# Second-layer MLP: block-product weight sums moved from VectorE to DRAM tiles built by DMA during the first layer's MLP

A Trainium2 kernel in Tile, reviewed for correctness before it was run.

## The reference

~~~python
import jax
import jax.numpy as jnp
from jax import lax
import numpy as np
D_MODEL = 1024
BATCH = 1
SEQ = 128
DEPTH = 2
DEC_BATCH = 1
DEC_SEQ = 512
PAST_LEN = 128
N_GROUPS = 4
GROUP_W = D_MODEL // N_GROUPS
HEAD_DIM = 64
CONV_CH = GROUP_W
CONV_WIDTH = 3
SGU_W = GROUP_W
SGU_HEADS = SGU_W // HEAD_DIM
CHUNK = 128
MLA_HEADS = 4
MLA_NOPE = 64
MLA_ROPE = 32
MLA_V = GROUP_W // MLA_HEADS
MLA_Q_LORA = D_MODEL // 4
MLA_KV_LORA = D_MODEL // 8
SWA_HEADS = GROUP_W // HEAD_DIM
SWA_KV_HEADS = 2
SWA_GROUP = SWA_HEADS // SWA_KV_HEADS
SWA_WINDOW = 128
SWA_BLOCK = 128
Q_BLOCK = 128
MLP_HIDDEN = 4 * D_MODEL
GRID_W = 64
ROPE_THETA = 10000.0
EPS = 1e-6
N_MOD = 6
IN_COLS = 3 * CONV_CH + 2 * SGU_W + MLA_Q_LORA + MLA_KV_LORA + MLA_ROPE + (SWA_HEADS + 2 * SWA_KV_HEADS) * HEAD_DIM
MLA_SCALE = (MLA_NOPE + MLA_ROPE) ** -0.5
SWA_SCALE = HEAD_DIM ** -0.5
NEG_INF = -1e30
kernel_name = 'hybrid_flow_prefix_step'
def rmsnorm(x, g):
    xf = x.astype(jnp.float32)
    y = xf * lax.rsqrt(jnp.mean(xf * xf, axis=-1, keepdims=True) + EPS)
    return (y * g.astype(jnp.float32)).astype(x.dtype)
def axial_rope_tables(n_tokens, rot_dim, dtype):
    rows = n_tokens // GRID_W
    row = jnp.repeat(jnp.arange(rows, dtype=jnp.float32), GRID_W)
    col = jnp.tile(jnp.arange(GRID_W, dtype=jnp.float32), rows)
    half = rot_dim // 2
    inv_freq = ROPE_THETA ** (-jnp.arange(0, half, 2, dtype=jnp.float32) / half)
    ang_r = row[:, None] * inv_freq[None, :]
    ang_c = col[:, None] * inv_freq[None, :]
    ang = jnp.concatenate([ang_r, ang_r, ang_c, ang_c], axis=-1)
    return jnp.cos(ang).astype(dtype), jnp.sin(ang).astype(dtype)
def apply_axial_rope(x, cos, sin):
    bshape = (cos.shape[0],) + (1,) * (x.ndim - 3) + (cos.shape[1],)
    cos = cos.reshape(bshape)
    sin = sin.reshape(bshape)
    x1, x2, x3, x4 = jnp.split(x, 4, axis=-1)
    rot = jnp.concatenate([-x2, x1, -x4, x3], axis=-1)
    return x * cos + rot * sin
def split_in_proj(z):
    sizes = (CONV_CH, CONV_CH, CONV_CH, 2 * SGU_W, MLA_Q_LORA, MLA_KV_LORA, MLA_ROPE,
             SWA_HEADS * HEAD_DIM, SWA_KV_HEADS * HEAD_DIM, SWA_KV_HEADS * HEAD_DIM)
    parts = []
    start = 0
    for size in sizes:
        parts.append(z[..., start:start + size])
        start += size
    return parts
def dwconv_centred(x, w):
    return lax.conv_general_dilated(
        x, w[:, None, :].astype(x.dtype), window_strides=(1,),
        padding=((CONV_WIDTH // 2, CONV_WIDTH // 2),),
        dimension_numbers=('NWC', 'WIO', 'NWC'), feature_group_count=x.shape[-1])
def chunk_sgu(uv, norm_g, w_s, b_s):
    z = jax.nn.gelu(uv)
    u, v = jnp.split(z, 2, axis=-1)
    v = rmsnorm(v, norm_g)
    bsz, n, _ = v.shape
    vh = v.reshape(bsz, n // CHUNK, CHUNK, SGU_HEADS, HEAD_DIM)
    sv = jnp.einsum('hpq,bcqhd->bcphd', w_s, vh) + b_s.T[None, None, :, :, None]
    return u * sv.reshape(bsz, n, SGU_W)
def mla_expand(c_kv, k_pe, w_kv_up):
    bsz, n, _ = c_kv.shape
    kv = (c_kv @ w_kv_up).reshape(bsz, n, MLA_HEADS, MLA_NOPE + MLA_V)
    k_nope, v = kv[..., :MLA_NOPE], kv[..., MLA_NOPE:]
    k_rope = jnp.broadcast_to(k_pe[:, :, None, :], (bsz, n, MLA_HEADS, MLA_ROPE))
    return jnp.concatenate([k_nope, k_rope], axis=-1), v
def blocked_attention(q, k, v, scale):
    bsz, n_q, n_h, d_k = q.shape
    qb = q.reshape(bsz, n_q // Q_BLOCK, Q_BLOCK, n_h, d_k).transpose(1, 0, 2, 3, 4)
    kf = k.astype(jnp.float32)
    def one_block(q_blk):
        s = jnp.einsum('bqhd,bkhd->bhqk', q_blk.astype(jnp.float32), kf) * scale
        p = jax.nn.softmax(s, axis=-1)
        return jnp.einsum('bhqk,bkhd->bqhd', p.astype(v.dtype), v)
    out = lax.map(one_block, qb)
    return out.transpose(1, 0, 2, 3, 4).reshape(bsz, n_q, n_h, v.shape[-1])
def sink_column(sink, like):
    col = sink.astype(jnp.float32).reshape(SWA_KV_HEADS, SWA_GROUP)[:, :, None, None]
    return jnp.broadcast_to(col, like.shape[:-1] + (1,))
def gqa_sink_blocked(q, k, v, sink):
    bsz, n_q = q.shape[:2]
    qb = q.reshape(bsz, n_q // Q_BLOCK, Q_BLOCK, SWA_KV_HEADS, SWA_GROUP, HEAD_DIM).transpose(1, 0, 2, 3, 4, 5)
    kf = k.astype(jnp.float32)
    def one_block(q_blk):
        s = jnp.einsum('bqngd,bsnd->bngqs', q_blk.astype(jnp.float32), kf) * SWA_SCALE
        p = jax.nn.softmax(jnp.concatenate([s, sink_column(sink, s)], axis=-1), axis=-1)[..., :-1]
        return jnp.einsum('bngqs,bsnd->bqngd', p.astype(v.dtype), v)
    out = lax.map(one_block, qb)
    return out.transpose(1, 0, 2, 3, 4, 5).reshape(bsz, n_q, SWA_HEADS * HEAD_DIM)
def banded_sink_attention(q, k, v, k_ctx, v_ctx, sink):
    bsz, n = q.shape[:2]
    nb = n // SWA_BLOCK
    qb = q.reshape(bsz, nb, SWA_BLOCK, SWA_KV_HEADS, SWA_GROUP, HEAD_DIM).astype(jnp.float32)
    def band(t):
        tb = t.reshape(bsz, nb, SWA_BLOCK, SWA_KV_HEADS, HEAD_DIM)
        zero = jnp.zeros_like(tb[:, :1])
        prev = jnp.concatenate([zero, tb[:, :-1]], axis=1)
        nxt = jnp.concatenate([tb[:, 1:], zero], axis=1)
        return jnp.concatenate([prev, tb, nxt], axis=2)
    k_band, v_band = band(k), band(v)
    blk = jnp.arange(nb)[:, None] * SWA_BLOCK
    q_pos = blk + jnp.arange(SWA_BLOCK)[None, :]
    k_pos = blk - SWA_BLOCK + jnp.arange(3 * SWA_BLOCK)[None, :]
    kp = k_pos[:, None, :]
    valid = (jnp.abs(q_pos[:, :, None] - kp) <= SWA_WINDOW) & (kp >= 0) & (kp < n)
    s_band = jnp.einsum('bcqngd,bcknd->bcngqk', qb, k_band.astype(jnp.float32)) * SWA_SCALE
    s_band = jnp.where(valid[None, :, None, None, :, :], s_band, NEG_INF)
    s_ctx = jnp.einsum('bcqngd,bsnd->bcngqs', qb, k_ctx.astype(jnp.float32)) * SWA_SCALE
    logits = jnp.concatenate([s_band, s_ctx, sink_column(sink, s_band)], axis=-1)
    p = jax.nn.softmax(logits, axis=-1).astype(v.dtype)
    n_band = 3 * SWA_BLOCK
    out = (jnp.einsum('bcngqk,bcknd->bcqngd', p[..., :n_band], v_band)
           + jnp.einsum('bcngqs,bsnd->bcqngd', p[..., n_band:-1], v_ctx))
    return out.reshape(bsz, n, SWA_HEADS * HEAD_DIM)
def mixer_front(h, p):
    bsz, n, _ = h.shape
    z = h @ p['w_in']
    a_b, a_c, a_x, sgu_uv, cq, ckv, k_pe, sq, sk, sv = split_in_proj(z)
    y_conv = a_b * dwconv_centred(a_c * a_x, p['conv_w'])
    y_sgu = chunk_sgu(sgu_uv, p['sgu_norm'], p['sgu_w'], p['sgu_b'])
    q_mla = (rmsnorm(cq, p['q_norm']) @ p['w_q_up']).reshape(bsz, n, MLA_HEADS, MLA_NOPE + MLA_ROPE)
    c_kv = rmsnorm(ckv, p['kv_norm'])
    q_swa = sq.reshape(bsz, n, SWA_KV_HEADS, SWA_GROUP, HEAD_DIM)
    k_swa = sk.reshape(bsz, n, SWA_KV_HEADS, HEAD_DIM)
    v_swa = sv.reshape(bsz, n, SWA_KV_HEADS, HEAD_DIM)
    return y_conv, y_sgu, q_mla, c_kv, k_pe, q_swa, k_swa, v_swa
def mix_context(h, p):
    bsz, n, _ = h.shape
    y_conv, y_sgu, q_mla, c_kv, k_pe, q_swa, k_swa, v_swa = mixer_front(h, p)
    k_mla, v_mla = mla_expand(c_kv, k_pe, p['w_kv_up'])
    y_mla = blocked_attention(q_mla, k_mla, v_mla, MLA_SCALE).reshape(bsz, n, MLA_HEADS * MLA_V)
    y_swa = gqa_sink_blocked(q_swa, k_swa, v_swa, p['sink'])
    y = jnp.concatenate([y_conv, y_sgu, y_mla, y_swa], axis=-1) @ p['w_out']
    return y, (c_kv, k_pe, k_swa, v_swa)
def mix_latent(h, p, ckv_ctx, kpe_ctx, k_ctx, v_ctx):
    bsz, n, _ = h.shape
    y_conv, y_sgu, q_mla, c_kv, k_pe, q_swa, k_swa, v_swa = mixer_front(h, p)
    cos_m, sin_m = axial_rope_tables(n, MLA_ROPE, h.dtype)
    q_mla = jnp.concatenate([q_mla[..., :MLA_NOPE], apply_axial_rope(q_mla[..., MLA_NOPE:], cos_m, sin_m)], axis=-1)
    k_lat, v_lat = mla_expand(c_kv, apply_axial_rope(k_pe, cos_m, sin_m), p['w_kv_up'])
    k_cm, v_cm = mla_expand(ckv_ctx, kpe_ctx, p['w_kv_up'])
    y_mla = blocked_attention(q_mla, jnp.concatenate([k_lat, k_cm], axis=1),
                              jnp.concatenate([v_lat, v_cm], axis=1), MLA_SCALE).reshape(bsz, n, MLA_HEADS * MLA_V)
    cos_s, sin_s = axial_rope_tables(n, HEAD_DIM, h.dtype)
    y_swa = banded_sink_attention(apply_axial_rope(q_swa, cos_s, sin_s), apply_axial_rope(k_swa, cos_s, sin_s),
                                  v_swa, k_ctx, v_ctx, p['sink'])
    return jnp.concatenate([y_conv, y_sgu, y_mla, y_swa], axis=-1) @ p['w_out']
def squared_relu_mlp(h, w1, w2):
    return jnp.square(jax.nn.relu(h @ w1)) @ w2
def modulate(x, g, shift, scale):
    return rmsnorm(x, g) * (1 + scale) + shift
def trunk_layer(x, mod, p, mix_fn):
    shift1, scale1, gate1, shift2, scale2, gate2 = jnp.split(mod, N_MOD, axis=-1)
    y, ctx_state = mix_fn(modulate(x, p['norm1'], shift1, scale1))
    x = x + gate1 * y
    x = x + gate2 * squared_relu_mlp(modulate(x, p['norm2'], shift2, scale2), p['w1'], p['w2'])
    return x, ctx_state
def setup_inputs(seed: int = 0) -> dict:
    key = jax.random.key(seed)
    ks = jax.random.split(key, 26)
    def nrm(k, shape, scale=1.0):
        return jax.random.normal(k, shape, dtype=jnp.float32) * scale
    def gain(k, shape):
        return 1.0 + 0.02 * jax.random.normal(k, shape, dtype=jnp.float32)
    return {
        'x_prompt': nrm(ks[0], (BATCH, SEQ, D_MODEL)),
        'x_sample': nrm(ks[1], (DEC_BATCH, DEC_SEQ, D_MODEL)),
        'cache_mla_ckv': nrm(ks[2], (DEC_BATCH, DEPTH, PAST_LEN, MLA_KV_LORA)),
        'cache_mla_kpe': nrm(ks[3], (DEC_BATCH, DEPTH, PAST_LEN, MLA_ROPE)),
        'cache_swa_k': nrm(ks[4], (DEC_BATCH, DEPTH, PAST_LEN, SWA_KV_HEADS, HEAD_DIM)),
        'cache_swa_v': nrm(ks[5], (DEC_BATCH, DEPTH, PAST_LEN, SWA_KV_HEADS, HEAD_DIM)),
        'c': nrm(ks[6], (DEC_BATCH, D_MODEL)),
        'c_ctx': nrm(ks[7], (D_MODEL,)),
        'w_ada': nrm(ks[8], (DEPTH, D_MODEL, N_MOD * D_MODEL), 0.5 * D_MODEL ** -0.5),
        'b_ada': nrm(ks[9], (DEPTH, N_MOD * D_MODEL), 0.01),
        'norm1': gain(ks[10], (DEPTH, D_MODEL)),
        'norm2': gain(ks[11], (DEPTH, D_MODEL)),
        'w_in': nrm(ks[12], (DEPTH, D_MODEL, IN_COLS), D_MODEL ** -0.5),
        'conv_w': nrm(ks[13], (DEPTH, CONV_WIDTH, CONV_CH), CONV_WIDTH ** -0.5),
        'sgu_norm': gain(ks[14], (DEPTH, SGU_W)),
        'sgu_w': nrm(ks[15], (DEPTH, SGU_HEADS, CHUNK, CHUNK), CHUNK ** -0.5),
        'sgu_b': nrm(ks[16], (DEPTH, SGU_HEADS, CHUNK), 0.02),
        'mla_q_norm': gain(ks[17], (DEPTH, MLA_Q_LORA)),
        'mla_w_q_up': nrm(ks[18], (DEPTH, MLA_Q_LORA, MLA_HEADS * (MLA_NOPE + MLA_ROPE)), MLA_Q_LORA ** -0.5),
        'mla_kv_norm': gain(ks[19], (DEPTH, MLA_KV_LORA)),
        'mla_w_kv_up': nrm(ks[20], (DEPTH, MLA_KV_LORA, MLA_HEADS * (MLA_NOPE + MLA_V)), MLA_KV_LORA ** -0.5),
        'swa_sink': nrm(ks[21], (DEPTH, SWA_HEADS)),
        'w_out': nrm(ks[22], (DEPTH, D_MODEL, D_MODEL), D_MODEL ** -0.5),
        'mlp_w1': nrm(ks[23], (DEPTH, D_MODEL, MLP_HIDDEN), D_MODEL ** -0.5),
        'mlp_w2': nrm(ks[24], (DEPTH, MLP_HIDDEN, D_MODEL), MLP_HIDDEN ** -0.5),
        'final_norm': gain(ks[25], (D_MODEL,)),
    }
def reference(x_prompt, x_sample, cache_mla_ckv, cache_mla_kpe, cache_swa_k, cache_swa_v, c, c_ctx,
              w_ada, b_ada, norm1, norm2, w_in, conv_w, sgu_norm, sgu_w, sgu_b, mla_q_norm, mla_w_q_up,
              mla_kv_norm, mla_w_kv_up, swa_sink, w_out, mlp_w1, mlp_w2, final_norm):
    xp = x_prompt
    xs = x_sample
    ckv_list, kpe_list, k_list, v_list = [], [], [], []
    for l in range(DEPTH):
        p = {'norm1': norm1[l], 'norm2': norm2[l], 'w_in': w_in[l], 'conv_w': conv_w[l],
             'sgu_norm': sgu_norm[l], 'sgu_w': sgu_w[l], 'sgu_b': sgu_b[l], 'q_norm': mla_q_norm[l],
             'w_q_up': mla_w_q_up[l], 'kv_norm': mla_kv_norm[l], 'w_kv_up': mla_w_kv_up[l],
             'sink': swa_sink[l], 'w_out': w_out[l], 'w1': mlp_w1[l], 'w2': mlp_w2[l]}
        mod_ctx = (jax.nn.silu(c_ctx) @ w_ada[l] + b_ada[l])[None, None, :]
        mod_lat = (jax.nn.silu(c) @ w_ada[l] + b_ada[l])[:, None, :]
        xp, (ckv_l, kpe_l, k_l, v_l) = trunk_layer(xp, mod_ctx, p, lambda h, p=p: mix_context(h, p))
        ckv_list.append(ckv_l)
        kpe_list.append(kpe_l)
        k_list.append(k_l)
        v_list.append(v_l)
        xs, _ = trunk_layer(
            xs, mod_lat, p,
            lambda h, p=p, l=l: (mix_latent(h, p, cache_mla_ckv[:, l], cache_mla_kpe[:, l],
                                            cache_swa_k[:, l], cache_swa_v[:, l]), None))
    y_prompt = rmsnorm(xp, final_norm)
    y_sample = rmsnorm(xs, final_norm)
    new_mla_ckv = jnp.stack(ckv_list, axis=1)
    new_mla_kpe = jnp.stack(kpe_list, axis=1)
    new_swa_k = jnp.stack(k_list, axis=1)
    new_swa_v = jnp.stack(v_list, axis=1)
    return (y_prompt, y_sample, new_mla_ckv, new_mla_kpe, new_swa_k, new_swa_v)
_drawn_inputs = setup_inputs
def setup_inputs(seed=0):
    import zlib
    import numpy as np
    out = dict(_drawn_inputs(seed))
    spreads = {}
    factors = {'cache_mla_ckv': 8.0,
     'cache_mla_kpe': 8.0,
     'cache_swa_k': 5.786,
     'cache_swa_v': 5.015,
     'norm1': 2.842,
     'norm2': 4.886,
     'sgu_norm': 29.5,
     'sgu_b': 28.47,
     'mla_q_norm': 8.0,
     'mla_kv_norm': 8.342,
     'swa_sink': 200.0,
     'final_norm': 20.691}
    for name, (base, spread) in spreads.items():
        noise = np.random.default_rng([zlib.crc32(name.encode()), seed]).standard_normal(out[name].shape)
        drawn = base * np.exp(spread * noise) if base else spread * noise
        out[name] = jnp.asarray(drawn.astype(out[name].dtype))
    for name, factor in factors.items():
        out[name] = (out[name] * factor).astype(out[name].dtype)
    return out
~~~

## The kernel before

This version passed the check below.

Parts that the change does not touch are left out, as marked.

~~~python
from contextlib import ExitStack
import numpy as np
import concourse.bass as bass
import concourse.tile as tile
from concourse import mybir
from concourse._compat import with_exitstack
from concourse.masks import make_identity
F32 = mybir.dt.float32
F32R = mybir.dt.float32r
BF16 = mybir.dt.bfloat16
AF = mybir.ActivationFunctionType
ALU = mybir.AluOpType
AX = mybir.AxisListType
PSUM = bass.MemoryType.PSUM
D = 1024
KT = 8
LAT = 512
CTX = 128
TOK = LAT + CTX
DEPTH = 2
HID = 4096
EPS = 1e-6
MLA_SCALE = 96 ** -0.5
SWA_SCALE = 0.125
GELU_C = 0.044715
K_FIRST = (0, 1, 2, 3, 6, 7, 4, 5)
K_PAIRS = (0, 4, 1, 5, 2, 6, 3, 7)
NB = 4
C1 = ((1, 1),)
C2 = ((1, 1, 0), (1, 0, 0), (1, 1, 0), (1, 0, 0), (1, 0, 0), (1, 0, 0), (1, 0, 0), (1, 0, 0), (0, 1, 0))
GELU_S = float(np.sqrt(2.0 / np.pi))
HALVES = ((0, 384), (384, 256))
HT = TOK // 2
REGIONS = (((0, 384, 0),), ((384, 128, 0), (512, 128, 1)))
U_SQ, U_SK, U_AC, U_AX, U_AB = 0, 2, 3, 5, 7
U_W1 = 9
U_W2 = 41
N_UNITS = 73
V_BADA, V_N1, V_N2, V_QN, V_CW, V_SB, V_END = 0, 48, 56, 64, 66, 72, 76
R_KV, R_SG, R_SINK, R_END = 0, 128, 384, 388
@with_exitstack
def step_kernel(ctx, tc, xT, wf, wt, wt3, wo1, wo2, wq, wkvs, wada, wnat, wnat2, vec, rows, fnorm, cvec, cache, kpec,
                masks, rope_s, rope_q, rope_k, o_y, o_ckv, o_kpe, o_k, o_v):
    nc = tc.nc
    const = ctx.enter_context(tc.tile_pool(name="const", bufs=1))
    pool_a = ctx.enter_context(tc.tile_pool(name="pa", bufs=12))
    pool_b = ctx.enter_context(tc.tile_pool(name="pb", bufs=6))
    pool_p = ctx.enter_context(tc.tile_pool(name="pp", bufs=5))
    rawp = ctx.enter_context(tc.tile_pool(name="raw", bufs=3))
    hlp = ctx.enter_context(tc.tile_pool(name="hl", bufs=4))
    t2 = ctx.enter_context(tc.tile_pool(name="t2", bufs=3))
    sm = ctx.enter_context(tc.tile_pool(name="sm", bufs=2))
    mm = ctx.enter_context(tc.tile_pool(name="mm", bufs=2, space=PSUM))
    fl = ctx.enter_context(tc.tile_pool(name="fl", bufs=2, space=PSUM))
    s2 = ctx.enter_context(tc.tile_pool(name="s2", bufs=2, space=PSUM))
    phase = {}
    def open_phase(name, **pools):
        phase["stack"] = ExitStack()
        for key, bufs in pools.items():
            phase[key] = phase["stack"].enter_context(
                tc.tile_pool(name=f"{key}_{name}", bufs=bufs, reuse_waits="tile"))
    def close_phase():
        phase.pop("stack").close()
    uid = [0]
    def nm(s):
        uid[0] += 1
        return f"{s}_{uid[0]}"
    turn = [0]
    def bank(s="bk", which=None):
        if which is None:
            which = turn[0]
            turn[0] ^= 1
        return (mm, fl)[which].tile([128, 512], F32, tag=("mm", "fl")[which], name=nm(s))
    def bank2(s="bk2"):
        return s2.tile([128, 2, 512], F32, tag="s2", name=nm(s))
    def ta(shape, s, dt=F32R):
        return pool_a.tile(shape, dt, tag="a", name=nm(s))
    def tb(shape, s, dt=F32R):
        return pool_b.tile(shape, dt, tag="b", name=nm(s))
    def tp(shape, s):
        return pool_p.tile(shape, F32, tag="p", name=nm(s))
    def tt(shape, s, dt=F32R):
        return phase["pt"].tile(shape, dt, tag="t", name=nm(s))
    def pair():
        return [ta([128, 2, TOK], "y") for _ in range(2)]
    def tmp2(shape, s):
        return t2.tile(shape, F32, tag="t2", name=nm(s))
    def f(ap):
        return ap.bitcast(F32)
    x = const.tile([128, KT, TOK], F32, name="x")
    cb = const.tile([128, 2, D], F32, name="cb")
    cs = const.tile([128, 2, KT], F32, name="cs")
    nc.sync.dma_start(out=cs, in_=cvec)
    vecs = []
    for l in range(DEPTH):
        vecs.append(const.tile([128, V_END], F32, name=f"vec{l}"))
    nc.sync.dma_start(out=vecs[0], in_=vec[0])
    for k in range(0, KT, 2):
        nc.scalar.dma_start(out=x[:, k:k + 2, :], in_=xT[:, k:k + 2, :])
    ident = const.tile([128, 128], F32, name="ident")
    make_identity(nc, ident)
    ones = const.tile([128, 1], F32, name="ones")
    nc.vector.memset(ones, 1.0)
    mhalf = const.tile([128, 8], F32, name="mhalf")
    nc.gpsimd.memset(mhalf, -0.5)
    fn = const.tile([128, KT], F32, name="fn")
    def late_consts():
        nc.sync.dma_start(out=vecs[1], in_=vec[1])
        nc.sync.dma_start(out=fn, in_=fnorm)
    ce = const.tile([128, 2, KT], F32, name="ce")
    nc.scalar.activation(ce, cs, AF.Exp, scale=-1.0)
# ... lines 112 to 123 left out
    modt = [const.tile([128, 2, 48], F32, name=f"mod{l}") for l in range(DEPTH)]
    mods = [[modt[l][:, g, :] for g in range(2)] for l in range(DEPTH)]
    gains = [[[const.tile([128, KT], F32, name=f"gain{l}{g}{n}") for n in range(2)] for g in range(2)]
             for l in range(DEPTH)]
    def ada_tile(l, ct, pool=None):
        raw = pool([128, D], "adaw", F32) if pool else rawp.tile([128, D], F32, tag="raw", name=nm("adaw"))
        nc.sync.dma_start(out=raw, in_=wada[l, ct])
        junk = bank2("junk").rearrange("p a b -> p (a b)")
        for g in range(2):
            nc.vector.tensor_tensor_reduce(
                out=raw if g else junk, in0=raw, in1=cb[:, g, :], op0=ALU.mult, op1=ALU.add, scale=1.0,
                scalar=vecs[l][:, V_BADA + ct:V_BADA + ct + 1], accum_out=mods[l][g][:, ct:ct + 1])
        v, k = divmod(ct, KT)
        if v in (1, 4):
            gain(l, v // 4, k, 1)
    def gain(l, n, k, w):
        base, c0 = (V_N1, V_N2)[n], (KT, 4 * KT)[n] + k
        for g in range(2):
            nc.vector.scalar_tensor_tensor(
                out=gains[l][g][n][:, k:k + w], in0=mods[l][g][:, c0:c0 + w], scalar=1.0,
                in1=vecs[l][:, base + k:base + k + w], op0=ALU.add, op1=ALU.mult)
    class AdaRows:
        def __init__(self, k0, nk):
            self.k0, self.nk = k0, nk
            self.ps = bank2("adar") if nk == 4 else bank("adar").rearrange("p (v n) -> p v n", v=2)
        def step(self, k, raw):
            w = 128 * self.nk
            for v in range(2):
                nc.tensor.matmul(self.ps[0:2, v, :], lhsT=cs[:, :, k], rhs=raw[:, w * v:w * v + w],
                                 start=(k == 0 and (v == 0 or self.nk == 4)),
                                 stop=(k == KT - 1 and (v == 1 or self.nk == 4)))
        def finish(self):
            k0, nk = self.k0, self.nk
            r = ta([128, 2, 128 * nk], "adas", F32)
            nc.scalar.copy(r[0:2], self.ps[0:2])
            pt = bank("adat")
            for v in range(2):
                for k in range(nk):
                    c0 = 2 * (nk * v + k)
                    nc.tensor.transpose(pt[:, c0:c0 + 2], r[0:2, v, 128 * k:128 * k + 128], ident[0:2, 0:2])
            for v in range(2):
                c0 = KT * v + k0
                nc.vector.tensor_tensor(
                    out=modt[0][:, :, c0:c0 + nk].rearrange("p g k -> p k g"),
                    in0=pt[:, 2 * nk * v:2 * nk * (v + 1)].rearrange("p (k g) -> p k g", g=2),
                    in1=vecs[0][:, V_BADA + c0:V_BADA + c0 + nk].unsqueeze(2).to_broadcast([128, nk, 2]), op=ALU.add)
            gain(0, 0, k0, nk)
    def ada_stream():
        for v in range(2, 6):
            for k in range(KT):
                yield 0, v * KT + k
        for ct in range(48):
            yield 1, ct
    ada_it = ada_stream()
    def ada_steps(n, pool=None):
        for _ in range(n):
            t = next(ada_it, None)
            if t is not None:
                ada_tile(*t, pool)
    def load_unit(src, n=1024, pool=False):
        raw = rawp.tile([128, 1024], F32, tag="raw", name=nm("raw"))
        nc.sync.dma_start(out=raw[:, :n], in_=src)
        hl = hlp.tile([128, 2, 1024], F32R, tag="hl", name=nm("hl"))
        nc.scalar.copy(hl[:, 0, :n], raw[:, :n])
        (nc.gpsimd if pool else nc.vector).tensor_sub(hl[:, 1, :n], raw[:, :n], f(hl[:, 0, :n]))
        return hl
    def transpose(out, src):
        nc.tensor.transpose(out, src, ident)
    def mm3(out, lhs, rhs, start, stop, more=False):
        nc.tensor.matmul(out, lhsT=lhs[0], rhs=rhs[0], start=start, stop=False, skip_group_check=more)
        nc.tensor.matmul(out, lhsT=lhs[0], rhs=rhs[1], start=False, stop=False, skip_group_check=more)
        nc.tensor.matmul(out, lhsT=lhs[1], rhs=rhs[0], start=False, stop=stop, skip_group_check=more)
    def split(h_out, l_out, src):
        nc.scalar.copy(h_out, src)
        nc.vector.tensor_sub(l_out, src, f(h_out))
    class Norm:
        def __init__(self):
            self.rb = None
            self.s = tp([128, TOK], "ss")
        def add(self, k, t0, n, pool=False):
            if k == 0:
                nc.scalar.activation(self.s[:, t0:t0 + n], x[:, k, t0:t0 + n], AF.Square)
                return
            sq = tmp2([128, 384], "sq")
            nc.scalar.activation(sq[:, :n], x[:, k, t0:t0 + n], AF.Square)
            (nc.gpsimd if pool else nc.vector).tensor_add(self.s[:, t0:t0 + n], self.s[:, t0:t0 + n], sq[:, :n])
        def start(self):
            for k in range(KT):
                for t0, n in HALVES:
                    self.add(k, t0, n)
            self.rb = tp([128, TOK], "rbs")
            for half in range(2):
# ... lines 216 to 218 left out
        def rstd(self, half):
# ... lines 220 to 226 left out
            st = sm.tile([128, 2, 4], F32, tag="nst", name=nm("nst"))
            nc.vector.tensor_scalar(out=st[:, 0, :nt], in0=ps[:, :nt], scalar1=1.0 / D, scalar2=EPS,
                                    op0=ALU.mult, op1=ALU.add)
            nc.gpsimd.tensor_tensor(out=st[:, 1, :nt], in0=st[:, 0, :nt], in1=mhalf[:, :nt], op=ALU.pow)
            for i in range(nt):
                nc.tensor.matmul(rb[:, 128 * i:128 * (i + 1)],
                                 lhsT=st[:, 1, i:i + 1].to_broadcast([128, 128]), rhs=ident,
                                 start=True, stop=True)
            return rb
    def first_modulate():
        h = [ta([128, 2, TOK], "h") for _ in range(KT)]
# ... lines 238 to 241 left out
        for k in range(KT):
            raw = (tb if k % 2 == 0 or k >= 6 else tt)([128, D], "adan", F32)
            nc.sync.dma_start(out=raw, in_=wnat[k])
            ar.step(k, raw)
        ts = [None] * KT
        for i in range(3):
# ... lines 248 to 257 left out
        for k in range(0, KT, 2):
            raw = tb([128, 2, 512], "adan", F32)
            nc.sync.dma_start(out=raw, in_=wnat2[:, k:k + 2, :])
            for i in range(2):
                ar.step(k + i, raw[:, i, :])
        ar.finish()
        for k in K_FIRST:
# ... lines 265 to 270 left out
        late_consts()
        return h
    class Modulate:
        def __init__(self, norm, l, which):
            self.norm, self.l, self.which, self.sh = norm, l, which, (0, 24)[which]
            self.h, self.rb = [None] * KT, [None] * 2
            self.hf = None
        def step(self, half, k):
            if half == 0:
                self.h[k] = ta([128, 2, TOK], "h")
# ... lines 281 to 289 left out
            for t0, n, g in REGIONS[half]:
# ... lines 291 to 293 left out
                nc.scalar.activation(hh, t[:, o:o + n], AF.Identity, bias=shift)
                if self.hf is not None:
                    nc.scalar.activation(self.hf[k % 4][:, k // 4, t0:t0 + n], t[:, o:o + n], AF.Identity,
                                         bias=shift)
                nc.vector.scalar_tensor_tensor(
                    out=self.h[k][:, 1, t0:t0 + n], in0=t[:, o:o + n], scalar=shift,
                    in1=f(hh), op0=ALU.add, op1=ALU.subtract)
    class Final:
        def __init__(self, norm):
            self.norm, self.rb, self.h = norm, [None] * 2, None
        def step(self, half, k):
            t0, n = HALVES[half]
            if k == 0:
# ... lines 307 to 311 left out
            if k % 2:
                (nc.sync if k % 4 == 1 else nc.scalar).dma_start(out=o_y[:, k - 1:k + 1, t0:t0 + n],
                                                                 in_=self.y[:, :, :n])
    class Blocks(Modulate):
# ... lines 316 to 318 left out
        def sums(self, s):
# ... lines 320 to 322 left out
            if s % 2 == 0:
                t3 = phase["me"].tile([128, 2, 2, HT], F32R, tag="t3", bufs=1, name=nm("t3")) if s else \
# ... lines 325 to 336 left out
            nc.vector.tensor_sub(b21, b21, t2_)
            for k, src in (("t2", t2_), ("t3", t3), ("t1", b12), ("t4", b21)):
                split(op[k][s][:, 0, :], op[k][s][:, 1, :], src)
    def act(h, k, t0, n):
        return h[k][:, 0, t0:t0 + n], h[k][:, 1, t0:t0 + n]
    def gate_add(ps, m, half, l, gate, norm):
        b0 = HALVES[half][0]
        for t0, n, g in REGIONS[half]:
            nc.vector.scalar_tensor_tensor(
                out=x[:, m, t0:t0 + n], in0=ps[:, t0 - b0:t0 - b0 + n],
                scalar=mods[l][g][:, gate + m:gate + m + 1], in1=x[:, m, t0:t0 + n],
                op0=ALU.mult, op1=ALU.add)
        if norm is not None:
            norm.add(m, *HALVES[half], m < 6)
    def layer(l, h, next_norm, nxt):
        vl = vecs[l]
        lay = phase["lay"]
        wide = tt([128, 768], "wide", F32)
        nc.sync.dma_start(out=wide, in_=masks)
        msk = lay.tile([128, 768], BF16, tag="msk", name=nm("msk"))
        nc.vector.tensor_copy(msk, wide)
        rq = lay.tile([128, TOK], F32, tag="rq", name=nm("rq"))
        nc.sync.dma_start(out=rq, in_=rope_q)
        row = lay.tile([128, R_END], F32, tag="row", name=nm("row"))
        nc.sync.dma_start(out=row, in_=rows[l].partition_broadcast(128))
        nsink = lay.tile([128, 4], F32, tag="nsink", name=nm("nsink"))
        nc.vector.tensor_scalar_mul(nsink, row[:, R_SINK:R_SINK + 4], -1.0)
# ... lines 364 to 386 left out
        st = lay.tile([128, 3, 8], F32, tag="st", name=nm("st"))
        rstd = lay.tile([128, 3, 8], F32, tag="rstd", name=nm("rstd"))
        def tm_rstd(kind, tiles, width, pre=1.0):
            a, b = tiles[0], tiles[-1] + 1
            nc.vector.tensor_scalar(out=st[:, kind, a:b], in0=st[:, kind, a:b], scalar1=pre / width,
                                    scalar2=EPS, op0=ALU.mult, op1=ALU.add)
            nc.gpsimd.tensor_tensor(out=rstd[:, kind, a:b], in0=st[:, kind, a:b], in1=mhalf[:, a:b], op=ALU.pow)
        def sumsq(kind, t, src):
            junk = tmp2([128, 256], "junk")
            nc.scalar.activation(junk[:, :src.shape[-1]], src, AF.Square, accum_out=st[:, kind, t:t + 1])
        cq = tb([128, 5, 256], "cq", F32)
        ckp = tb([128, 1280], "ckp", F32)
        ckv = ckp[:, 0:640].rearrange("p (t d) -> p t d", t=5)
        kp = ckp[:, 640:1280].rearrange("p (t d) -> p t d", t=5)
        def evac_q(t, ps):
# ... lines 402 to 409 left out
            if t == 4:
                nc.sync.dma_start(out=o_kpe[l], in_=kp[:, 4, 0:32])
                rk = tp([128, 4, 2, 32], "rk")
                nc.sync.dma_start(out=rk, in_=rope_k)
                kr = tmp2([128, 2, 4, 32], "kr")
                src = kp[:, 0:4, 0:32]
                nc.vector.tensor_mul(kr[:, 0], src, rk[:, :, 0, :])
                for b in range(2):
                    o = kr[:, 1].rearrange("p t (a b i) -> p t a b i", a=2, b=2)[:, :, :, b, :]
                    s = src.rearrange("p t (a b i) -> p t a b i", a=2, b=2)[:, :, :, 1 - b, :]
                    w = rk[:, :, 1, :].rearrange("p t (a b i) -> p t a b i", a=2, b=2)[:, :, :, b, :]
                    nc.vector.tensor_mul(o, s, w)
                nc.vector.tensor_add(src, kr[:, 0], kr[:, 1])
                for i in range(1, 4):
                    nc.gpsimd.tensor_copy(kp[:, :, 32 * i:32 * i + 32], kp[:, :, 0:32])
        u_t = ta([128, 5, 256], "u", F32)
        v_t = ta([128, 5, 256], "v", F32)
        vhl = [tb([128, 5, 256], "vhl") for _ in range(2)]
        def gelu2(out, ps):
            a = tmp2([128, 256], "ga")
            nc.scalar.activation(a, ps, AF.Square)
            nc.vector.scalar_tensor_tensor(out=a, in0=a, scalar=1.0 / GELU_C, in1=ps, op0=ALU.add, op1=ALU.mult)
            nc.scalar.activation(a, a, AF.Tanh, scale=GELU_S * GELU_C)
            nc.vector.scalar_tensor_tensor(out=out, in0=a, scalar=1.0, in1=ps, op0=ALU.add, op1=ALU.mult)
        def evac_u(t, ps):
            nc.scalar.copy(ckv[:, t, :], ps[:, 256:384])
# ... lines 436 to 444 left out
            if t == 4:
                nc.sync.dma_start(out=o_ckv[l], in_=ckv[:, 4, :])
        kw = tb([128, 2, TOK], "kw")
        vw = tb([128, 5, 2, 2, 64], "vw")
        vctx = lay.tile([128, 128], F32, tag="vctx", name=nm("vctx"))
# ... lines 450 to 513 left out
        xc = lay.tile([128, 3, 128], F32, tag="xc", name=nm("xc"))
# ... lines 515 to 573 left out
        RNG = ((0, 3), (0, 4), (1, 4), (2, 3))
        MSK = (384, 128, 128, 0)
        ORDER = ((0, 1, 2, 3), (2, 3, 4, 1))
# ... lines 577 to 582 left out
        PS, PTS = {}, {}
        def swa_front(i):
# ... lines 585 to 587 left out
            S = bank2("S")
            P = PS[i] = [tp([128, 512], "P") for _ in range(2)]
            a = sm.tile([128, 4, 2], F32, tag="as", name=nm("as"))
# ... lines 591 to 610 left out
        def swa_back(i):
            hq, hf = divmod(i, 2)
            n, g = divmod(hq, 2)
            P = PS.pop(i)
            PT = [tt([128, 2, 2, 256], "PT") for _ in range(2)]
# ... lines 616 to 638 left out
        def ctx_softmax(S, P, snk):
            a = sm.tile([128, 4, 4], F32, tag="ac", name=nm("ac"))
# ... lines 641 to 663 left out
        def swa_ctx_front():
            S2 = bank2("sc")
            S = [S2[:, i // 2, 128 * (i % 2):128 * (i % 2) + 128] for i in range(4)]
# ... lines 667 to 670 left out
            P = PS["ctx"] = tt([128, 4, 128], "pc", F32)
            ctx_softmax(S, P, True)
            yield
        def swa_ctx_back():
            P = PS.pop("ctx")
# ... lines 676 to 716 left out
        ckx = lay.tile([128, 2, 128], F32R, tag="ckx", name=nm("ckx"))
        kx = lay.tile([128, 4, 128], F32, tag="kx", name=nm("kx"))
        qx = lay.tile([128, 4, 128], F32, tag="qx", name=nm("qx"))
        vm = [ta([128, 5, 2, 2, 64], "vm") for _ in range(2)]
        vmx = lay.tile([128, 256], F32, tag="vmx", name=nm("vmx"))
        kk = [tb([128, 2, TOK], "kk") for _ in range(2)]
        NOPE = (slice(0, 64), slice(64, 128))
        ROPE = (slice(64, 128), slice(0, 64))
        def mla_ckv():
            ckc = tmp2([128, 128], "ckc")
            nc.sync.dma_start(out=ckc, in_=cache[l, :, 0, :])
            ps = bank("ckt", 0)
            for i in range(4):
# ... lines 730 to 737 left out
        def mla_kpe():
            kpc = tmp2([128, 128], "kpc")
            nc.sync.dma_start(out=kpc, in_=kpec[l])
            ps = bank("kpt", 0)
            for i in range(4):
# ... lines 743 to 781 left out
        def mla_q(pair, qq):
            for t0, n in HALVES:
                e = min(t0 + n, LAT) - t0
                pq = [bank("qup", 0) for _ in range(2)]
                for z in (1, 0):
                    for k in range(2):
                        c0 = 512 * k + 256 * pair + 128 * z
                        mm3(pq[z][:, :n], (up["q"][:, 0, c0:c0 + 128], up["q"][:, 1, c0:c0 + 128]),
                            (cqT[k][:, 0, t0:t0 + n], cqT[k][:, 1, t0:t0 + n]), k == 0, k == 1)
                rot = tmp2([128, 384], "rot")
                nc.vector.tensor_mul(rot[:, :n], pq[1][:, :n], rq[:, t0:t0 + n])
                for i in range(2):
                    r = ROPE[i]
                    nc.scalar.copy(qq[i][r, 0, t0:t0 + e], rot[r, :e])
                    nc.gpsimd.tensor_sub(qq[i][r, 1, t0:t0 + e], rot[r, :e], f(qq[i][r, 0, t0:t0 + e]))
                    r = NOPE[i]
                    nc.scalar.activation(qq[i][r, 0, t0:t0 + e], pq[0][r, :e], AF.Copy, scale=MLA_SCALE)
# ... lines 799 to 805 left out
        def mla_front(i):
            hd, hf = divmod(i, 2)
            ke, qq = kk[hd % 2], qqs[hd]
            P = PS[i] = [tp([128, TOK], "Pm") for _ in range(2)]
            a = sm.tile([128, 4, 2], F32, tag="as", name=nm("as"))
            for j in range(2):
                c = 2 * hf + j
                S = bank2("S")
# ... lines 814 to 819 left out
                nc.vector.reciprocal(a[:, 3, j:j + 1], a[:, 1, j:j + 1])
                nc.gpsimd.tensor_scalar(out=P[j], in0=P[j], scalar1=a[:, 3, j:j + 1], scalar2=1.0,
                                        op0=ALU.mult, op1=ALU.mult)
                yield
        def mla_back(i):
            hd, hf = divmod(i, 2)
            P = PS.pop(i)
            PT = [tt([128, 2, 2, 256], "PTm") for _ in range(3)]
# ... lines 828 to 847 left out
        def mla_ctx_front():
            S = bank2("sc")[:, 0, :].rearrange("p (h k) -> p h k", h=4)
            for hd in range(4):
                nc.tensor.matmul(S[:, hd, :], lhsT=qx[:, hd, :], rhs=kx[:, hd, :], start=True, stop=True)
            P = PS["ctx"] = tp([128, 4, 128], "pc")
            ctx_softmax(S, P, False)
            yield
        def mla_ctx_back():
            P = PS.pop("ctx")
# ... lines 857 to 920 left out
        norm2 = Norm()
        blocks = l == DEPTH - 1
        mod = Blocks(norm2, l, 1)
        uo = [load_unit(wo2[l, i]) for i in range(2)]
        def parts2(m):
            return [(6 + k, uo[m // 4], 512 * k + 128 * (m % 4)) for k in range(2)]
        def out2(m, half, parts):
            out_tile(m, half, parts, norm2)
# ... lines 929 to 933 left out
        for m in range(NB, 8):
            out2(m, 1, parts1(load_unit(wo1[l, m], 768)) + parts2(m))
            while m > NB and done * (7 - NB) < 6 * (m - NB):
                if done == 0 and blocks:
                    mod.keep()
                mod.step(0, K_PAIRS[done])
                done += 1
        mod.step(0, K_PAIRS[6])
        mod.step(0, K_PAIRS[7])
        close_phase()
        if blocks:
            open_phase(f"mlp{l}", me=1)
        me = phase.get("me")
        class Pair:
            def __init__(self, p, u=None):
                self.p = p
                pool = (lambda: me.tile([128, 2, TOK], F32R, tag="u", bufs=2, name=nm("u"))) if p % 3 == 0 \
                    else (lambda: tb([128, 2, TOK], "u"))
                self.u = u or [pool(), pool()]
                self.r, self.q = [None] * 2, [None] * 2
            def plain(self, us, i, half, tail=None):
                t0, n = HALVES[half]
                ps = bank("w1")
                u, ui = us[i], self.u[i]
                for z, k in enumerate(K_PAIRS):
                    mm3(ps[:, :n], (u[:, 0, 128 * k:128 * (k + 1)], u[:, 1, 128 * k:128 * (k + 1)]),
                        act(mod.h, k, t0, n), z == 0, z == KT - 1)
                r, q = tp([128, 384], "rr")[:, :n], tp([128, 384], "rq")[:, :n]
                hh = ui[:, 0, t0:t0 + n]
                nc.scalar.activation(r, ps[:, :n], AF.Relu)
                nc.scalar.activation(hh, r, AF.Square)
                if blocks:
                    nc.scalar.activation(q, r, AF.Square)
                else:
                    nc.gpsimd.tensor_mul(q, r, r)
                nc.vector.tensor_sub(ui[:, 1, t0:t0 + n], q, f(hh))
            def load(self):
                self.raw = []
                for i in range(2):
                    raw = rawp.tile([128, 2, 512], F32, tag="raw", name=nm("raw"))
                    nc.sync.dma_start(out=raw, in_=wf[l, U_W1 + 2 * self.p + i].rearrange("p (a b) -> p a b", a=2))
                    self.raw.append(raw)
            def hl(self, src, n=2):
                t = hlp.tile([128, 2, 2, 512], F32R, tag="hl", name=nm("hl"))
                split(t[:, 0, :n], t[:, 1, :n], src)
                return t
            def w1(self):
                self.wa = self.hl(self.raw[0])
            def w2(self):
                r1, r2 = self.raw
                s23 = me.tile([128, 2, 512], F32, tag="s", bufs=2, name=nm("s"))
                s14 = me.tile([128, 2, 512], F32, tag="s", bufs=2, name=nm("s"))
                nc.vector.tensor_add(s14[:, 0], r2[:, 0], r2[:, 1])
                nc.vector.tensor_add(s23[:, 0], r1[:, 0], s14[:, 0])
                nc.vector.tensor_add(s23[:, 1], r1[:, 0], r2[:, 0])
                nc.vector.tensor_add(s14[:, 1], r1[:, 1], s23[:, 0])
                self.ws23 = self.hl(s23)
                self.ws14 = self.hl(s14)
                self.w22 = self.hl(r2[:, 1:2], 1)
            def mul(self, ps, w, i, op, start):
                for s in range(4):
                    c = slice(128 * s, 128 * s + 128)
                    b = mod.op[op][s]
                    mm3(ps, (w[:, 0, i, c], w[:, 1, i, c]), (b[:, 0, :], b[:, 1, :]), start and s == 0, s == 3,
                        not start)
            def first(self):
                self.a = bank("qa")[:, :HT]
                self.mul(self.a, self.wa, 0, "b11", True)
                self.q1 = me.tile([128, HT], F32, tag="q1", bufs=1, name=nm("q1"))
                nc.scalar.copy(self.q1, self.a)
            def second(self):
                self.mul(self.a, self.wa, 1, "b21", False)
                self.r[0] = tp([128, TOK], "rr")
                nc.scalar.activation(self.r[0][:, :HT], self.a, AF.Relu)
            def square(self, i):
                r, u = self.r[i], self.u[i]
                nc.scalar.activation(u[:, 0, :], r, AF.Square)
                nc.scalar.activation(r, r, AF.Square)
                nc.vector.tensor_sub(u[:, 1, :], r, f(u[:, 0, :]))
            def rest(self):
                bv = bank("qb")[:, :HT]
                cd = bank2("qcd")
                c, d = cd[:, 0, :HT], cd[:, 1, :HT]
                self.mul(bv, self.ws23, 0, "t2", True)
                v, w = tmp2([128, HT], "V"), tmp2([128, HT], "W")
                nc.vector.tensor_sub(v, bv, self.q1)
                self.mul(c, self.ws23, 1, "t3", True)
                nc.vector.tensor_add(w, c, v)
                self.second()
                self.mul(d, self.ws14, 0, "t1", True)
                r0, r1 = self.r[0], tp([128, TOK], "rr")
                self.r[1] = r1
                nc.vector.tensor_sub(r1[:, HT:], w, d)
                self.mul(c, self.w22, 0, "t4", False)
                nc.vector.tensor_add(r1[:, :HT], c, v)
                nc.scalar.activation(r1, r1, AF.Relu)
                self.square(1)
                self.mul(d, self.ws14, 1, "b22", False)
                nc.vector.tensor_sub(r0[:, HT:], d, v)
                nc.scalar.activation(r0[:, HT:], r0[:, HT:], AF.Relu)
                self.square(0)
        def full(p):
# ... lines 1036 to 1040 left out
            x_.rest()
            return x_.u
        def two_plain(j):
            get = ta if j % 2 == 0 else tb
            two = [Pair(2 * j + i, [get([128, 2, TOK], "u") for _ in range(2)]) for i in range(2)]
            for i in range(4):
                w = load_unit(wf[l, U_W1 + 4 * j + i])
                for half in range(2):
                    two[i // 2].plain([w, w], i % 2, half)
                if l == 0:
                    ada_steps((3, 3, 2, 0)[i] if j == 1 else 1)
            return two[0].u + two[1].u
        def mlp2_tile(ut, u, m, half, nrm):
            t0, n = HALVES[half]
            ps = bank("w2")
            for k in range(4):
                c0 = 256 * k + 128 * (m % 2)
                mm3(ps[:, :n], (u[:, 0, c0:c0 + 128], u[:, 1, c0:c0 + 128]), act(ut, k, t0, n), k == 0, k == 3)
            gate_add(ps, m, half, l, 40, nrm)
        def mlp2(j, ut):
            if j < 7:
                for i in range(4):
                    u = load_unit(wf[l, U_W2 + 4 * j + i])
                    for m in (2 * i, 2 * i + 1):
                        for half in range(2):
                            mlp2_tile(ut, u, m, half, None)
                    if l == 0:
                        ada_steps(1)
            else:
                us = [load_unit(wf[l, U_W2 + 4 * j + i]) for i in range(4)]
                for m in range(8):
                    mlp2_tile(ut, us[m // 2], m, 0, next_norm)
                for m in range(8):
                    mlp2_tile(ut, us[m // 2], m, 1, next_norm)
                    if m >= 2:
                        nxt.step(0, m - 2)
                for half, k in ((0, 6), (0, 7)) + tuple((1, k) for k in range(KT)):
                    nxt.step(half, k)
        head = [Pair(p, None if blocks else [ta([128, 2, TOK], "u") for _ in range(2)]) for p in range(2)]
        ws = [load_unit(wf[l, U_W1 + i], pool=True) for i in range(4)]
        for half in range(2):
            for i in range(4):
                head[i // 2].plain(ws[2 * (i // 2):2 * (i // 2) + 2], i % 2, half)
                if half == 0 and i == 0:
                    for k in K_PAIRS:
                        mod.step(1, k)
        us = head[0].u + head[1].u
        if blocks:
            for s in range(4):
                mod.sums(s)
            mlp2(0, us)
            us = full(2) + full(3)
            for j in range(1, 8):
                if j < 7:
                    nxt_us = full(2 * j + 2)
                mlp2(j, us)
                if j < 7:
                    us = nxt_us + full(2 * j + 3)
            close_phase()
            del phase["me"]
        else:
            for j in range(8):
# ... lines 1103 to 1115 left out
def _rope(dim):
    rows = LAT // 64
    row = np.repeat(np.arange(rows, dtype=np.float32), 64)
    col = np.tile(np.arange(64, dtype=np.float32), rows)
# ... lines 1120 to 1126 left out
    sign[2 * q:3 * q] = -1
    return np.cos(ang).astype(np.float32), (np.sin(ang) * sign).astype(np.float32)
def _fm(v):
    return np.swapaxes(v.reshape(v.shape[:-1] + (-1, 128)), -1, -2)
def _units(w, kts, cols):
    return w.reshape(kts, 128, cols).transpose(1, 0, 2).reshape(128, kts * cols)
def _pack(inp):
    c = np.ascontiguousarray
# ... lines 1135 to 1138 left out
    ab, ac, ax, u, v, cq, ckv, kpe, sq, sk, sv = np.split(
        w_in, np.cumsum([256, 256, 256, 256, 256, 256, 128, 32, 256, 128]), axis=-1)
    wf = np.empty((DEPTH, N_UNITS, 128, 1024), np.float32)
    wt = np.empty((DEPTH, 2, 4, 128, 768), np.float32)
    wt3 = np.empty((DEPTH, 4, 128, 576), np.float32)
# ... lines 1144 to 1147 left out
    for l in range(DEPTH):
        s4 = sq[l].reshape(D, 2, 2, 64)
        for g in range(2):
            wf[l, U_SQ + g] = _units(s4[:, :, g, :].reshape(D, 128), KT, 128)
        wf[l, U_SK] = _units(sk[l], KT, 128)
        for i in range(2):
            s = slice(128 * i, 128 * i + 128)
            wf[l, U_AC + i] = _units(ac[l][:, s], KT, 128)
            wf[l, U_AX + i] = _units(ax[l][:, s], KT, 128)
            wf[l, U_AB + i] = _units(ab[l][:, s], KT, 128)
        w = inp["w_out"][l]
        w = np.concatenate([w[0:512], w[768:1024], w[512:768]])
# ... lines 1160 to 1163 left out
        for m in range(32):
            wf[l, U_W1 + m] = _units(inp["mlp_w1"][l][:, 128 * m:128 * m + 128], KT, 128)
        for j in range(8):
            for i in range(4):
                wf[l, U_W2 + 4 * j + i] = _units(
                    inp["mlp_w2"][l][512 * j:512 * j + 512, 256 * i:256 * i + 256], 4, 256)
        b0 = np.concatenate([u[l], ckv[l]], axis=-1)
# ... lines 1171 to 1185 left out
        wkvs[l, :, 512:] = inp["sgu_w"][l].transpose(2, 0, 1).reshape(128, 512)
    a["wo1"], a["wo2"], a["wf"], a["wt"], a["wt3"], a["wq"], a["wkvs"] = wo1, wo2, wf, wt, wt3, wq, wkvs
    wa = inp["w_ada"][0].reshape(KT, 128, 6, D)
    a["wnat"] = c(wa[:, :, 0:2, 0:512].reshape(KT, 128, D))
# ... lines 1190 to 1202 left out
    a["kpec"] = c(np.tile(inp["cache_mla_kpe"][0].transpose(0, 2, 1), (1, 4, 1)))
# ... lines 1204 to 1218 left out
    a["rope_k"] = c(np.stack([cs.reshape(4, 128, 32), sn.reshape(4, 128, 32)], axis=2).transpose(1, 0, 2, 3))
    return a
_ORDER = ["xT", "wf", "wt", "wt3", "wo1", "wo2", "wq", "wkvs", "wada", "wnat", "wnat2", "vec", "rows", "fnorm", "cvec", "cache", "kpec",
          "masks", "rope_s", "rope_q", "rope_k"]
_OUTS = [(128, KT, TOK), (DEPTH, 128, 128), (DEPTH, 128, 32), (DEPTH, 128, 128), (DEPTH, 128, 128)]
def kernel(**inputs):
# ... lines 1225 to 1229 left out
    for name in _ORDER:
        arr = packed[name]
        arrays[f"in_{name}"] = arr
        args.append(nc.dram_tensor(f"in_{name}", arr.shape, mybir.dt.from_np(arr.dtype), kind="ExternalInput").ap())
    for i, shape in enumerate(_OUTS):
        args.append(nc.dram_tensor(f"out_{i}", shape, F32, kind="ExternalOutput").ap())
# ... lines 1236 to 1239 left out
    yt = y.transpose(2, 1, 0).reshape(TOK, D)
    return (np.ascontiguousarray(yt[LAT:])[None], np.ascontiguousarray(yt[:LAT])[None], ckv[None], kpe[None],
            np.ascontiguousarray(k.transpose(0, 2, 1)).reshape(DEPTH, 128, 2, 64)[None],
            v.reshape(DEPTH, 128, 2, 64)[None])
~~~

## The change

In the second layer, the first MLP matrix is multiplied by a seven-product block scheme that needs four sums of weight blocks per pair of units. The change takes those sums off VectorE. During the later part of layer 0's MLP, a `WeightSums` object copies blocks of `wf` into DRAM tiles and adds further blocks with accumulating DMAs, in a four-stage pipeline over weight groups. `Pair.load` then fetches the finished sums straight into the `s` tiles and skips the quarter of the raw weights that is no longer read.

~~~diff
--- before.py
+++ after.py
@@ -60,8 +60,9 @@
             phase[key] = phase["stack"].enter_context(
                 tc.tile_pool(name=f"{key}_{name}", bufs=bufs, reuse_waits="tile"))
     def close_phase():
         phase.pop("stack").close()
+    dram = ctx.enter_context(tc.tile_pool(name="ws", bufs=1, space=bass.MemoryType.DRAM))
     uid = [0]
     def nm(s):
         uid[0] += 1
         return f"{s}_{uid[0]}"
@@ -179,8 +180,46 @@
         for _ in range(n):
             t = next(ada_it, None)
             if t is not None:
                 ada_tile(*t, pool)
+    class WeightSums:
+        def __init__(self, l, c0, n):
+            self.l, self.c0, self.n, self.t = l, c0, n, 0
+            self.s23 = {}
+            self.s14 = {}
+        def of(self, p):
+            c, i = divmod(p, 2)
+            return self.s23[c][i], self.s14[c][i]
+        def step(self):
+            def blocks(c):
+                u = U_W1 + 4 * c
+                w = wf[self.l, u:u + 4].rearrange("(p i) q (a b) -> i a p q b", i=2, a=2)
+                return w[0, 0], w[0, 1], w[1, 0], w[1, 1]
+            def add(out, src):
+                nc.gpsimd.dma_start(out=out, in_=src, accum_op=ALU.add)
+            t = self.t
+            self.t += 1
+            for lag in (3, 2, 1, 0):
+                c = self.c0 + t - lag
+                if not self.c0 <= c < self.c0 + self.n:
+                    continue
+                a11, a12, a21, a22 = blocks(c)
+                if lag == 0:
+                    self.s23[c] = dram.tile([2, 128, 2, 512], F32, name=nm("ws23"))
+                    self.s14[c] = dram.tile([2, 128, 2, 512], F32, name=nm("ws14"))
+                s2, s3 = (self.s23[c][:, :, z, :] for z in range(2))
+                s1, s4 = (self.s14[c][:, :, z, :] for z in range(2))
+                if lag == 0:
+                    for out, src in ((s1, a21), (s3, a11), (s2, a11), (s4, a12)):
+                        nc.scalar.dma_start(out=out, in_=src)
+                elif lag == 1:
+                    add(s1, a22)
+                    add(s3, a21)
+                elif lag == 2:
+                    add(s2, s1)
+                else:
+                    add(s4, s2)
+    wsums = {1: WeightSums(1, 1, 7)}
     def load_unit(src, n=1024, pool=False):
         raw = rawp.tile([128, 1024], F32, tag="raw", name=nm("raw"))
         nc.sync.dma_start(out=raw[:, :n], in_=src)
         hl = hlp.tile([128, 2, 1024], F32R, tag="hl", name=nm("hl"))
@@ -970,27 +1009,27 @@
             def load(self):
                 self.raw = []
                 for i in range(2):
                     raw = rawp.tile([128, 2, 512], F32, tag="raw", name=nm("raw"))
-                    nc.sync.dma_start(out=raw, in_=wf[l, U_W1 + 2 * self.p + i].rearrange("p (a b) -> p a b", a=2))
+                    w = wf[l, U_W1 + 2 * self.p + i].rearrange("p (a b) -> p a b", a=2)
+                    nc.sync.dma_start(out=raw[:, i:], in_=w[:, i:])
                     self.raw.append(raw)
+                self.s = []
+                for src in wsums[l].of(self.p):
+                    t = me.tile([128, 2, 512], F32, tag="s", bufs=2, name=nm("s"))
+                    nc.sync.dma_start(out=t, in_=src)
+                    self.s.append(t)
             def hl(self, src, n=2):
                 t = hlp.tile([128, 2, 2, 512], F32R, tag="hl", name=nm("hl"))
                 split(t[:, 0, :n], t[:, 1, :n], src)
                 return t
             def w1(self):
                 self.wa = self.hl(self.raw[0])
             def w2(self):
-                r1, r2 = self.raw
-                s23 = me.tile([128, 2, 512], F32, tag="s", bufs=2, name=nm("s"))
-                s14 = me.tile([128, 2, 512], F32, tag="s", bufs=2, name=nm("s"))
-                nc.vector.tensor_add(s14[:, 0], r2[:, 0], r2[:, 1])
-                nc.vector.tensor_add(s23[:, 0], r1[:, 0], s14[:, 0])
-                nc.vector.tensor_add(s23[:, 1], r1[:, 0], r2[:, 0])
-                nc.vector.tensor_add(s14[:, 1], r1[:, 1], s23[:, 0])
+                s23, s14 = self.s
                 self.ws23 = self.hl(s23)
                 self.ws14 = self.hl(s14)
-                self.w22 = self.hl(r2[:, 1:2], 1)
+                self.w22 = self.hl(self.raw[1][:, 1:2], 1)
             def mul(self, ps, w, i, op, start):
                 for s in range(4):
                     c = slice(128 * s, 128 * s + 128)
                     b = mod.op[op][s]
@@ -1065,8 +1104,10 @@
                         for half in range(2):
                             mlp2_tile(ut, u, m, half, None)
                     if l == 0:
                         ada_steps(1)
+                        if 4 * j + i >= 16:
+                            wsums[1].step()
             else:
                 us = [load_unit(wf[l, U_W2 + 4 * j + i]) for i in range(4)]
                 for m in range(8):
                     mlp2_tile(ut, us[m // 2], m, 0, next_norm)
~~~

## The check

The check is the build for the chip, then a run in the instruction-level simulator with its race detector on. The run must end, and the outputs must be finite and agree with the reference within bounds. The ways it can end:

A. it passes
B. a data race: two accesses to the same memory (SBUF, PSUM or DRAM) that nothing orders, a PSUM bank conflict among them
C. a semaphore race: a wait that different increments can meet, or an increment or clear that is not ordered with a wait and can change what the wait sees
D. deadlock or hang: instructions wait on each other for ever, whether the build finds the cycle, the simulator stops, or the run times out
E. NaN or inf turns up in an output or on the way
F. wrong values: finite, but they differ from the reference by more than the check allows
G. a read of memory that was never written or still holds another tile's data, or an access out of bounds
H. the build refuses the kernel: no space, an operand or instruction that the hardware rules do not allow, or a check of the builder such as low-precision accumulation
I. the chip stops the program with an error

## The review, before the run

**Algebra of the sums.** The old code made `s14[0] = a21+a22`, `s23[0] = a11+s14[0]`, `s23[1] = a11+a21` and `s14[1] = a12+s23[0]`. The new code seeds `(s1, a21), (s3, a11), (s2, a11), (s4, a12)`. It then runs `add(s1, a22)`, `add(s3, a21)`, `add(s2, s1)` and `add(s4, s2)`. With `s2, s3` as the two halves of `s23` and `s1, s4` as those of `s14`, all four match. Operands and fp32 grouping are unchanged.

**Indices.** `"(p i) q (a b) -> i a p q b"` puts unit `U_W1+4c+2p+i` at `w[i, a][p]`. `Pair` loads unit `U_W1+2P+i`, and `of` uses `divmod(P, 2)`, so the two agree. Group 7 reaches units 37 to 40, and `U_W2` starts at 41. Every DMA side is `[2, 128, 512]`, and the fetched `s23[c][i]` is `[128, 2, 512]`.

**Trip count.** `step` runs for `4*j+i` from 16 to 27, which is 12 calls. Groups 1 to 7 enter at t=0 to 6, and the lag-3 add of group 7 falls at t=9. Ten calls suffice, and the last two fall through `continue`. `full` is called for P=2 to 15, so c=1 to 7 and no key is missing. P=0 and 1 use `plain` and need no sums.

**DRAM tiles.** Writers are the ACT queue (seeds) and the Pool queue (adds, which also read); SP reads in `load`. Each name from `nm` is unique, as with the `const` tiles. All four halves are seeded before any accumulate, so no unwritten byte is read.

**Ordering of the adds.** This is the place that deserves the least trust. The Trainium skill's "DMA: Bandwidth & Descriptors" says an accumulate reads its destination and writes it later, and that queue order does not protect those bytes. The lag of one step is therefore not an ordering; a semaphore is needed.

Each hazard shows up as an overlap on a tracked tile:
- seed to add is write after write;
- `add(s2, s1)` and `add(s4, s2)` read tile regions written earlier;
- the fetch into `t` reads the whole tile row.

Tile derives waits for all of these. In steady state four Pool DMAs issue per step, and each dependent add comes three Pool DMAs after its producer. `s1` and `s4` interleave in one tile but share no bytes.

**Engine rules.** The same page restricts DMA accumulation to GpSimd, and `add` uses `nc.gpsimd`. There is no cast; both sides are fp32. Each add has 256 runs of 512 elements, below the stated 2048-element limit, and few descriptors per engine. Seeds on ACT are plain DRAM-to-DRAM copies.

**SBUF.** No SBUF tile is added. Visible pools give about 186 KB plus 25 KB for `me`. That fits the roughly 208 KiB left after the descriptor scratch ("SBUF — State Buffer"), so the scratch appears to be still reserved. The construction of `nc` is not shown.

**`s` slots.** Two `s` tiles per pair are now first written in `load` and last read by the two `hl` calls in `w2`. `full` finishes one pair before the next `load` in program order, so two slots suffice. The DMA waits for the previous pair's splits, and those splits do not wait on it. `raw` still takes two of three slots, and `hl` still takes four of four.

**Partial raw load.** `raw[:, i:]` leaves `raw[1][:, 0]` unwritten. The only remaining reader is `self.raw[1][:, 1:2]`. `raw[0]` is loaded whole, and `wa` reads both of its halves.

**PSUM and matmuls.** These are untouched, with the same operand order and flags.

The remaining doubt is whether the tooling accepts and tracks accumulating DRAM-to-DRAM DMAs; nothing in the code contradicts it.

Chances: A 82%, B 5%, C 2%, D 2%, E 1%, F 2%, G 1%, H 4%, I 1%.

Forecast: A

## The result

The version passed the check. It also gave the right result on a Trainium2 chip.

## Why

**Ordering of the accumulates.** Every sum is a chain over the same DRAM bytes. `nc.scalar.dma_start(out=out, in_=src)` seeds four halves, `add(s1, a22)` and `add(s3, a21)` follow one step later, then `add(s2, s1)`, then `add(s4, s2)`. The lag alone orders nothing. In steady state a step issues four Pool DMAs, and each dependent add comes three Pool DMAs after its producer.

The Trainium skill's "DMA: Bandwidth & Descriptors" says an accumulate holds nothing between its read and its write, and that sharing a queue gives no order. It also ties the engine count to the slowest dimension. As the code writes it, that dimension is 2 for `self.s23[c][:, :, z, :]`; what the instruction carries is not shown, so one DMA cannot be assumed to use the same engines as the next.

What orders the chain is that both ends are tiles from `dram = ctx.enter_context(tc.tile_pool(name="ws", ...))`. Each seed, add and fetch touches a tracked tile, so Tile orders any two that overlap where at least one writes. The waits themselves are not printed. The race detector accepted the result. The same buffers as raw DRAM addresses outside that tracking would have lost these waits (not run).

**Order inside the pipeline.** `add(s2, s1)` must see `a21 + a22`, so it must come after `add(s1, a22)`; the code has them at lags 2 and 1. Likewise `add(s4, s2)` must follow `add(s2, s1)`, and stands at lag 3. Had `add(s2, s1)` been placed at lag 1 ahead of `add(s1, a22)`, the program order itself would give `a11 + a21`, a finite wrong sum that no race check would flag (not run).

**Trips.** `if 4 * j + i >= 16` inside `if j < 7` covers values 16 to 27, which is 12 calls. Groups 1 to 7 enter at t=0 to 6 and the last add falls at t=9, so 10 calls are needed. A threshold of 19 would leave nine calls and skip group 7's `add(s4, s2)`. `s4` would then hold only `a12` for that group (not run).

**DRAM slots.** The pool has `bufs=1`, and all seven groups stay live until layer 1 reads them. `name=nm("ws23")` gives each tile its own name.

**Indices.** `rearrange("(p i) q (a b) -> i a p q b", i=2, a=2)` makes `w[i, a][p]` the half `a` of unit `U_W1 + 4c + 2p + i`. `Pair.load` uses unit `U_W1 + 2 * self.p + i`, and `of` uses `divmod(p, 2)`; these name the same units. The four sums match the removed `tensor_add` lines in operands and grouping.

**Partial load.** `raw[:, i:]` leaves `raw[1][:, 0]` unwritten. In the printed lines the only read of `self.raw[1]` is `self.raw[1][:, 1:2]`. Keeping a read of `r2[:, 0]` would have met unwritten or stale bytes (not run).

**Not settled.** No run leaves out a part, so no single wait is shown to be necessary. The body of `full` and the layer-0 loop over `mlp2` are partly left out. Whether the DMA sums equal the old VectorE sums bit for bit is not shown, only that the outputs stay within bounds.

## On a chip

A simulator pass leaves open how accumulating DMAs spread over several engines behave when a wait is missing: the DMA page named above says that a write landing between an accumulate's read and its write is lost. For this version the question is closed to the extent of the reported chip run, which gave the right result; how far the simulator models that window is not shown.

## The review in hindsight

The forecast was right. The deciding step was to refuse the lag as an ordering ("The lag of one step is therefore not an ordering; a semaphore is needed") and then to find the order in the overlaps on tracked tiles. The count of 12 calls against 10 ruled out a sum left unfinished, as far as the printed lines show.

One inference does not follow. "That fits the roughly 208 KiB left after the descriptor scratch" leads to "so the scratch appears to be still reserved". A total below that figure is consistent with a reserved scratch but does not show one; the passing runs do not show the reservation itself either, only that no failure came from it. The statement that "`full` finishes one pair before the next `load` in program order" also goes somewhat past the visible lines. Those show `x_.rest()` followed by `return x_.u`, but not where `load` is called.

## What to carry to other kernels

When sums move from a compute engine to accumulating DMAs, list every access to the bytes accumulated into, seeds and later reads included, and find a completion wait between any two of which one writes. Distance in the queue is not one. Then check that the program order matches the algebra, that the number of step calls covers entries plus the longest lag, and that buffers living across layers do not share a slot. Where a load is narrowed, follow every remaining reader of the part no longer written.
